# A change to a kernel

A Trainium2 kernel in Tile. Each change is traced through the code before it is run; then its result is given, and at the end why.

## The inputs

From the reference program:

~~~python
D_MODEL = 1024
BATCH = 1
SEQ = 512
DEPTH = 2
N_EVEN = (DEPTH + 1) // 2
N_ODD = DEPTH // 2
EPS = 1e-6
NEG = -1e30
TINY = 1e-30
Q_BLOCK = 128
D_FF = 2816
NUM_BUCKETS = 32
MAX_DISTANCE = 2048
N_BIAS_COLS = 16
MLA_HEADS = 8
MLA_Q_RANK = 256
MLA_KV_RANK = 128
MLA_NOPE = 64
MLA_ROPE = 32
MLA_V = 64
MLA_QK_DIM = MLA_NOPE + MLA_ROPE
ROPE_THETA = 10000.0
DIL_PATTERNS = ((128, 1), (512, 4), (2048, 16))
DIL_HEADS_PER_GROUP = 4
DIL_HEADS = DIL_HEADS_PER_GROUP * len(DIL_PATTERNS)
DIL_HEAD_DIM = 64
DIL_BIAS_COL0 = 0
SWA_HEADS = 8
SWA_KV_HEADS = 2
SWA_HEAD_DIM = 64
SWA_WINDOW = 128
SWA_BIAS_COL0 = 0
NSA_HEADS = 8
NSA_KV_HEADS = 2
NSA_HEAD_DIM = 64
NSA_CMP_LEN = 32
NSA_CMP_STRIDE = 16
NSA_CMP_HIDDEN = 128
NSA_SLC_BLOCK = 64
NSA_TOP_N = 16
NSA_WINDOW = 512
NSA_FORCE = 1e6
NSA_BIAS_COL0 = 8
AB_MLA_COLS = MLA_Q_RANK + MLA_KV_RANK + MLA_ROPE
AB_DIL_COLS = 3 * DIL_HEADS * DIL_HEAD_DIM
AB_IN = AB_MLA_COLS + AB_DIL_COLS
CD_IN = CD_SWA_COLS + CD_NSA_COLS
~~~

The reference program's inputs, by name, type and shape:

~~~text
x: float32 [1, 512, 1024]
rel_bias: float32 [32, 16]
ffn1_norm: float32 [2, 1024]
ffn1_w_gate: float32 [2, 1024, 2816]
ffn1_w_up: float32 [2, 1024, 2816]
ffn1_w_down: float32 [2, 2816, 1024]
mix_norm: float32 [2, 1024]
ffn2_norm: float32 [2, 1024]
ffn2_w_gate: float32 [2, 1024, 2816]
ffn2_w_up: float32 [2, 1024, 2816]
ffn2_w_down: float32 [2, 2816, 1024]
ab_w_in: float32 [1, 1024, 2720]
mla_q_a_norm: float32 [1, 256]
mla_w_q_b: float32 [1, 256, 768]
mla_kv_a_norm: float32 [1, 128]
mla_w_kv_b: float32 [1, 128, 1024]
mla_q_norm: float32 [1, 96]
mla_k_norm: float32 [1, 96]
dil_q_norm: float32 [1, 64]
dil_k_norm: float32 [1, 64]
ab_w_out: float32 [1, 768, 1024]
cd_w_in: float32 [1, 1024, 2072]
swa_q_norm: float32 [1, 64]
swa_k_norm: float32 [1, 64]
swa_sinks: float32 [1, 8]
nsa_q_norm: float32 [1, 64]
nsa_k_norm: float32 [1, 3, 64]
nsa_cmp_pos: float32 [1, 2, 32, 64]
nsa_cmp_w1: float32 [1, 2, 2048, 128]
nsa_cmp_w2: float32 [1, 2, 128, 64]
cd_w_out: float32 [1, 1024, 1024]
~~~

## The kernel

This version passes the check below. Parts that the changes do not touch are left out, as marked.

~~~python
import math
from contextlib import ExitStack
import numpy as np
import concourse.bass as bass
import concourse.tile as tile
from concourse import mybir
F32 = mybir.dt.float32
F32R = mybir.dt.float32r
I32 = mybir.dt.int32
AF = mybir.ActivationFunctionType
OP = mybir.AluOpType
AX = mybir.AxisListType
T = 512
D = 1024
KT = D // 128
FF = 2816
NF = FF // 128
HF = NF // 2
EPS = 1e-6
CONSTS = ("perm", "imask", "cs", "rgain", "lgain", "dgain", "mgain", "sgain", "ngain", "sinks", "cpos", "cw2", "cbig", "cok")
NORMS = 6
NB, NCOL = 32, 16
BIG = 1e30
EDGES = list(range(1, 17)) + [math.ceil(16 * 128 ** (k / 16)) for k in range(1, 16)]
FAMS = {"F0": (256, (0, 4), 1, 0, 128, 1),
        "F1": (128, (4, 8), 4, 0, 127, 1),
        "F2": (128, (8, 12), 4, 0, 124, 4),
        "F3": (256, (0, 8), 1, 0, 127, 1),
        "F4": (512, (8, 16), 1, 0, 511, 1)}
UNITS = {"x": 8, "xm": 16, "z": 26, "o": 8, "qk": 4, "e": 9, "t": 3, "h": 2, "b": 5}
BANKS = {"s": 2, "t": 2, "o": 1, "q": 1, "f": 2}
TERMS = ((0, 0), (1, 0), (0, 1))
ORDER0 = """a10 p0 a00 a01 a11 a20 a03 a21 h0 !a13 p1 s10 a02 !h1 !h2 !h3 h4 !s00 a12 a23 s02 !h5 !s11 a22 !h6
            !s12 s01 h7 !o00 o01 o10 !o11"""
SCALE_F, SCALE_D, SCALE_T, SCALE_W = "vgvg", "gavv", "ggav", "avgv"
SQUARE = "ggva"
PARTS0 = [1, 0], [3, 4, 5, 2]
ORDER1 = """c q0 C n S0 q1 !v D0 s00 u0 !s01 !u1 W0 s02 s03 w00 !S1 !W1 w01 w02 !w03 s10 !D1 s11 !w10 w11 s12
            !s13 w12 w13"""
PARTS1 = [5, 4], [2, 6], [1, 0, 3, 7]
def nat(x, i):
    return x[:, i * 128:(i + 1) * 128]
def res(x, i):
    return x.rearrange("p (s a) -> p a s", a=4)[:, i, :]
class Trunk:
    def __init__(self, ctx, tc, A):
        self.tc, self.nc, self.A = tc, tc.nc, A
        self.pu = ctx.enter_context(tc.tile_pool(name="pu", bufs=1))
        self.pw = ctx.enter_context(tc.tile_pool(name="pw", bufs=1))
        self.pc = ctx.enter_context(tc.tile_pool(name="pc", bufs=1))
        self.sm = ctx.enter_context(tc.tile_pool(name="sm", bufs=1))
        self.pd = ctx.enter_context(tc.tile_pool(name="pd", bufs=1, space=bass.MemoryType.DRAM))
        self.pp = ctx.enter_context(tc.tile_pool(name="pp", bufs=1, space=bass.MemoryType.PSUM))
        nc, c = self.nc, self.pc
        self.on = {"v": nc.vector, "g": nc.gpsimd}
        self.gn = c.tile([128, NORMS, KT], F32, name="gn")
        nc.sync.dma_start(self.gn, A["gains"])
        self.ones = c.tile([128, 128], F32, name="ones")
        nc.vector.memset(self.ones, 1.0)
        self.onesr = c.tile([128, 128], F32R, name="onesr")
        nc.vector.tensor_copy(self.onesr, self.ones)
    def load_consts(self):
        for n in CONSTS:
            t = self.pc.tile(list(self.A[n].shape), F32, name=n)
            setattr(self, n, t)
            self.nc.sync.dma_start(t, self.A[n])
    def consts(self):
        nc, c = self.nc, self.pc
        self.identr = c.tile([128, 128], F32R, name="identr")
        nc.vector.tensor_copy(self.identr, self.ident)
        for t, v in ((self.dgain, -0.125), (self.mgain, -96 ** -0.5)):
            nc.vector.tensor_scalar(t[:, 0:1], t[:, 0:1], t[:, 1:2], v, OP.mult, OP.mult)
        for t, k in ((self.sgain, 1), (self.ngain, 3)):
            for j in range(1, k + 1):
                nc.vector.tensor_scalar(t[:, j:j + 1], t[:, j:j + 1], t[:, 0:1], -0.125, OP.mult, OP.mult)
        nc.vector.tensor_scalar(self.sinks[:, 1], self.sinks[:, 0], -1.0, None, OP.mult)
    def u(self, tag, name, dt=F32):
        return self.pu.tile([128, 512], dt, name=name, tag=tag, bufs=UNITS[tag])
    def ps(self, tag, name, dt=F32):
        return self.pp.tile([128, 512], dt, name=name, tag=tag, bufs=BANKS[tag])
    def small(self, shape, name, bufs=2):
        return self.sm.tile(shape, F32, name=name, tag=name, bufs=bufs)
    def mid(self, shape, name):
        return self.sm.tile(shape, F32, name=name, tag="mid", bufs=4)
    def ahead(self, mark):
        return self.tc.high_priority(offset=self.tc.cur_priority - mark)
    def emit(self, order, steps):
        mark = self.mark = self.tc.cur_priority
        for name in order.split():
            step, *args = steps[name.strip("!")[0]], *map(int, name.strip("!")[1:])
            if name[0] == "!":
                with self.ahead(mark):
                    step(*args)
            else:
                step(*args)
    def load(self, src):
        a, b = src.shape[1:]
        raw = self.pw.tile([128, a * b], F32, name="raw", tag="raw", bufs=3)
        self.nc.sync.dma_start(raw, src.rearrange("p a b -> p (a b)"))
        return raw
    def weight_parts(self, n):
        return (self.pw.tile([128, n], F32R, name="w" + t, tag="w" + t, bufs=2) for t in ("hi", "lo"))
    def weight(self, src):
        a, b = src.shape[1:]
        raw = self.load(src)
        hi, lo = self.weight_parts(a * b)
        with self.tc.high_priority(offset=1000):
            self.split(raw, hi, lo)
        return tuple(t.rearrange("p (a b) -> p a b", a=a) for t in (hi, lo))
    def parts(self, src):
        raw, r = self.load(src), []
        n = src.shape[2]
        for i in range(src.shape[1]):
            h, l = (self.u("e", "wp", F32R)[:, :n] for _ in range(2))
            self.split(raw[:, i * n:i * n + n], h, l)
            r.append((h, l))
        return r
    def weights(self, src, per):
        r = []
        for a0 in range(0, src.shape[1], per):
            a1 = min(a0 + per, src.shape[1])
            h, l = self.weight(src[:, a0:a1])
            r += [(h[:, i], l[:, i]) for i in range(a1 - a0)]
        return r
    def mm3(self, p, terms):
        for n, (w, x) in enumerate(terms):
            self.nc.tensor.matmul(p, lhsT=w, rhs=x, start=n == 0, stop=n == len(terms) - 1)
    def split(self, src, hi, lo, scale=None):
        nc = self.nc
        if scale is None:
            nc.scalar.copy(hi, src)
            nc.vector.tensor_tensor(lo, src, hi.bitcast(F32), OP.subtract)
        else:
            nc.scalar.activation(hi, src, AF.Copy, scale=scale)
            nc.vector.scalar_tensor_tensor(lo, src, scale, hi.bitcast(F32), OP.mult, OP.subtract)
    def norm_tile(self, j, d, spill=False, squares=True):
        nc = self.nc
        x = self.x[d]
        if spill:
            nc.sync.dma_start(self.xd[d], x)
        hi, lo = self.u("xm", "xh", F32R), self.u("xm", "xl", F32R)
        self.split(x, hi, lo, self.gn[:, j, d:d + 1])
        self.xg.append((hi, lo))
        if squares:
            self.squares(d)
    def squares(self, d):
        nc, x = self.nc, self.x[d]
        if d == 0:
            self.sq = self.u("z", "sqa")
            nc.scalar.activation(self.sq, x, AF.Square)
        else:
            t = self.u("z", "sqt")
            nc.scalar.activation(t, x, AF.Square)
            nc.gpsimd.tensor_tensor(self.sq, self.sq, t, OP.add)
    def norm_scale(self, *sels):
        nc = self.nc
        sels = sels or (nat,)
        p, n = self.ps("q", "pss"), 4 * len(sels)
        for k in range(n):
            nc.tensor.matmul(p[:, k:k + 1], lhsT=sels[k // 4](self.sq, k % 4), rhs=self.ones[:, 0:1],
                             start=True, stop=True)
        r = self.small([128, n], "rms%d" % n)
        self.rsq(r, p[:, 0:n], D)
        return r
    def rsq(self, r, ss, n, s=None):
        nc = self.nc
        m = self.small(list(r.shape), "rsm")
        if s is None:
            nc.vector.tensor_scalar(m, ss, 1.0 / n, EPS, OP.mult, OP.add)
            self.rsqrt(r, m)
            return
        by = lambda x: x.rearrange("p (a b) -> p a b", a=4)
        sb = s[:, :, None].to_broadcast([128, 4, r.shape[1] // 4])
        nc.vector.tensor_tensor(by(m), by(ss), sb, OP.mult)
        nc.vector.tensor_tensor(by(m), by(m), sb, OP.mult)
        nc.vector.tensor_scalar(m, m, 1.0 / n, EPS, OP.mult, OP.add)
        self.rsqrt(r, m)
        nc.vector.tensor_tensor(by(r), by(r), sb, OP.mult)
    def rsqrt(self, r, m, t=None):
        nc = self.nc
        t = self.small(list(r.shape), "rst") if t is None else t
        nc.vector.tensor_scalar(r.bitcast(I32), m.bitcast(I32), -0.5, float(0x5F3759DF), OP.mult, OP.add)
        for _ in range(3):
            nc.vector.tensor_tensor(t, r, r, OP.mult)
            nc.vector.scalar_tensor_tensor(t, t, -0.5, m, OP.mult, OP.mult)
            nc.vector.scalar_tensor_tensor(r, t, 1.5, r, OP.add, OP.mult)
    def norm_wide(self):
        nc = self.nc
        h, l = self.u("z", "sqh", F32R), self.u("z", "sql", F32R)
        self.split(self.sq, h, l)
        p = self.ps("q", "pss")
        self.mm3(p, [(self.onesr, h), (self.onesr, l)])
        rb, m, t = (self.u("z", "rb") for _ in range(3))
        nc.vector.tensor_scalar(m, p, 1.0 / D, EPS, OP.mult, OP.add)
        self.rsqrt(rb, m, t)
        return rb
# ... lines 197 to 251 left out
    def load_x(self):
        nc = self.nc
        self.x, self.xg = [], []
        self.xd = [self.pd.tile([128, T], F32, name="xd%d" % d, tag="xd%d" % d) for d in range(KT)]
        w, starts = [], [0, 1, 2, 4, 6]
        for d in range(KT):
            if d % 4 == 0:
                raw = self.pw.tile([128, 1024], F32, name="raw", tag="raw", bufs=3)
# ... lines 260 to 270 left out
        self.ident = self.pc.tile([128, 128], F32, name="ident")
# ... lines 272 to 275 left out
    def bias_build(self):
        nc = self.nc
        rel = self.pc.tile([NCOL, NB], F32, name="rel")
        nc.sync.dma_start(rel, self.A["rel"])
        self.load_consts()
        yield
        self.consts()
        v = [self.u("z", "v" + n)[:NCOL, :min(c + 127, T)] for n, (c, *_) in FAMS.items()]
        full = v[-1]
        nc.gpsimd.tensor_scalar(rel, rel, -1.0, None, OP.mult)
        nc.gpsimd.tensor_copy(full[:, 496:512], rel[:, 16:32])
        for n in range(16, NB):
            lo, hi = EDGES[n - 1], min(EDGES[n], T) if n < NB - 1 else T
            if lo < hi:
                nc.gpsimd.tensor_copy(full[:, T - hi:T - lo], rel[:, NB - 1 - n:NB - n].to_broadcast([NCOL, hi - lo]))
        for t, (c, _, dist, d0, d1, step) in list(zip(v, FAMS.values()))[:-1]:
            nc.gpsimd.memset(t, BIG)
            nc.gpsimd.tensor_copy(t[:, c - 1 - d1:c - d0:step],
                                  full[:, T - 1 - d1 * dist:T - d0 * dist:step * dist])
        yield
        self.bias = {}
        for (name, (c, cols, *_)), t in zip(FAMS.items(), v):
            n = cols[1] - cols[0]
            if name == "F4":
                yield
                yield
            dr = self.bias[name] = self.pd.tile([n, 128, c + 127], F32, name="d" + name, tag="d" + name)
            for h in range(0, n, 4):
                hs, w = slice(cols[0] + h, cols[0] + h + 4), t.shape[1]
                nc.scalar.dma_start(dr[h:h + 4, :, :w], t[hs, None, :].to_broadcast([4, 128, w]))
                if w < c + 127:
                    nc.scalar.dma_start(dr[h:h + 4, :, w:], v[1][hs, None, 128:].to_broadcast([4, 128, 127]))
                yield
    def bias_load(self, name, h0, n, dst):
        dr = self.bias[name]
        c = FAMS[name][0]
        m = c + 127
        src = bass.AP(tensor=dr.tensor, offset=dr.offset + h0 * 128 * m + 127,
                      ap=[[m - 1, 128], [128 * m, n], [1, c]])
        with self.tc.high_priority(offset=self.tc.cur_priority - self.mark):
            self.nc.sync.dma_start(dst.rearrange("p (h c) -> p h c", c=c), src)
    def proj(self, src, sel, emit, tags="ff"):
        n = src.shape[2]
        banks = [self.ps(t, "pz") for t in tags]
        if len(banks) == 2:
            ps = [banks[i // 2][:, (i % 2) * 256:(i % 2) * 256 + n] for i in range(4)]
        else:
            ps = [b[:, :n] for b in banks]
        per = 1024 // n
        w = []
        for k0 in range(0, KT, per):
            ks = range(k0, min(k0 + per, KT))
            w += [(ks, self.weight(src[:, ks[0]:ks[-1] + 1]))]
        for ks, wt in w:
            for i in range(4):
                for k in ks:
                    for a, b in TERMS:
                        first = k == 0 and a == b and (i % 2 == 0 or len(banks) == 4)
                        self.nc.tensor.matmul(ps[i], lhsT=sel(self.xg[k][b], i), rhs=wt[a][:, k - ks[0]], start=first,
                                              stop=k == KT - 1 and b == 1, skip_group_check=True)
        for i in range(4):
            emit(i, ps[i])
    def head_norm(self, zs, dst=None, r=None):
        nc = self.nc
        h, w = zs[0].shape[1:]
        s = r
        rf = self.small([128, 4 * h], "hr", 3)
        r = rf.rearrange("p (a b) -> p a b", a=4)
        for i, z in enumerate(zs):
            t = self.u("h", "sq")
            tv = t[:, :h * w].rearrange("p (a b) -> p a b", a=h)
            if SQUARE[i] == "a":
                nc.scalar.activation(tv, z, AF.Square)
            else:
                self.on[SQUARE[i]].tensor_tensor(tv, z, z, OP.mult)
            nc.vector.tensor_reduce(r[:, i], tv, AX.X, OP.add)
        self.rsq(rf, rf, w, s)
        for i, z in enumerate(zs):
            if dst is None:
                nc.vector.tensor_tensor(z, z, r[:, i, :, None].to_broadcast([128, h, w]), OP.mult)
            else:
                nc.vector.tensor_tensor(dst[i], z[:, :, None, :].to_broadcast([128, h, 2, w]),
                                        r[:, i, :, None, None].to_broadcast([128, h, 2, w]), OP.mult)
    def transposes(self, p, blocks):
        for o, s in blocks:
            self.nc.tensor.transpose(p[:o[0], o[1]:o[1] + 128], s,
                                     self.identr if s.dtype == F32R else self.ident)
    def copy(self, dst, src, scale=None):
        nc = self.nc
        if scale is None:
            nc.scalar.copy(dst, src)
        else:
            nc.scalar.activation(dst, src, AF.Copy, scale=scale)
    def scores(self, sp, s, nbias, st, ss, init=3e38):
        nc = self.nc
        nc.vector.tensor_tensor_reduce(s, sp, nbias, 1.0, init, OP.add, OP.min, st)
        nc.scalar.activation(s, s, AF.Exp, bias=st, scale=-1.0, accum_out=ss)
    def qk(self, d, q, terms, start, cols):
        for n, (a, b) in enumerate(terms):
            self.nc.tensor.matmul(d, lhsT=a[:, q * 128:(q + 1) * 128], rhs=b[:, cols[0]:cols[1]],
                                  start=start and n == 0, stop=n == len(terms) - 1, skip_group_check=True)
    def full_scores(self, terms, bias):
        st, ss = self.small([128, 4], "st", 4), self.small([128, 4], "ss", 4)
        b2, b1, b0 = (self.ps("s", "s%d" % n) for n in range(3))
        dst = [b0[:, 0:256], b0[:, 256:512], b1[:, :384], b2]
        u0, u1, u2 = (self.u("e", "e%d" % n) for n in range(3))
        e = [u0[:, 0:128], u0[:, 256:512], u1[:, :384], u2]
# ... lines 383 to 390 left out
    def scale_rows(self, e, w, how):
        nc = self.nc
        if how == "a":
            nc.scalar.activation(e, e, AF.Copy, scale=w)
        else:
            self.on[how].tensor_scalar(e, e, w, 1.0, OP.mult, OP.mult)
    def pt(self, blocks, tag="t"):
        p = self.ps("t", "pt")
        self.transposes(p, [((128, n * 128), v) for n, v in enumerate(blocks)])
        t = self.u(tag, "th")
        n = len(blocks) * 128
        self.copy(t[:, :n], p[:, :n])
        return t
    def pv(self, o, v, t, start, stop):
        self.nc.tensor.matmul(o, lhsT=v, rhs=t, start=start, stop=stop, skip_group_check=True)
# ... lines 406 to 416 left out
    def band_pv(self, o, v, e, last):
        blk = lambda j, i: e[i][:, 128:256] if i == j else e[i][:, 0:128]
        a = self.pt([blk(0, 0), blk(0, 1), blk(1, 1), blk(1, 2)])
        self.pv(o[:, 0:256], v[0], a[:, 0:256], True, False)
        self.pv(o[:, 128:384], v[1], a[:, 256:512], False, False)
        b = self.pt([blk(2, 2), blk(2, 3), blk(3, 3)])
        self.pv(o[:, 256:512], v[2], b[:, 0:256], False, False)
        self.pv(o[:, 384:512], v[3], b[:, 256:384], False, last)
    def band_scores(self, terms, bias, st, ss, init=3e38, tag="e"):
        banks = [self.ps("s", "s0"), self.ps("s", "s1")]
        us = [self.u(tag, "e0"), self.u(tag, "e1")]
# ... lines 428 to 439 left out
        return e
    def tile_scores(self, terms, bias, st, ss):
        nc = self.nc
        p, u = self.ps("s", "s0"), self.u("xm", "e0")
# ... lines 444 to 451 left out
        uv = u.rearrange("p (i k) -> p i k", i=4)
        nc.gpsimd.tensor_tensor(uv, uv, mx[:, :, None].to_broadcast([128, 4, 128]), OP.add)
        nc.scalar.activation(u, u, AF.Exp, scale=-1.0)
        nc.vector.tensor_reduce(ss, uv, AX.X, OP.add)
        return e
    def out_projs(self, name, parts, f, nj):
        for n, ids in enumerate(parts):
            self.out_proj(self.A[name + str(n)], [f[k] for k in ids], nj if n == len(parts) - 1 else None, n == 0)
    def out_proj(self, src, feats, nj, reload=False):
        self.xg = []
        nf = len(feats)
        for d in range(KT):
            w = self.weights(src[d], nf)
            p = self.ps("f", "py")
            self.mm3(p, [(w[f][a], feats[f][b]) for f in range(nf) for a, b in TERMS])
            if reload:
                self.x[d] = self.u("x", "x")
                self.nc.sync.dma_start(self.x[d], self.xd[d])
            self.nc.vector.tensor_tensor(self.x[d], p, self.x[d], OP.add)
            if nj is not None:
                self.norm_tile(nj, d)
    def feature(self, o, tag):
        h, l = self.u(tag, "oh", F32R), self.u(tag, "ol", F32R)
        self.split(o, h, l)
        return h, l
    def mix0(self, nj):
        nc, A = self.nc, self.A
        two = lambda x, i: x[i // 2][:, (i % 2) * 256:(i % 2) * 256 + 256]
        zm = [self.u("z", "zm") for _ in range(4)]
        self.proj(A["abl"], nat, lambda i, p: self.copy(zm[i][:, :416], p), "sstt")
        rr = self.norm_scale(nat, res)
        r = rr[:, 0:4], rr[:, 4:8]
        lat = self.latents(zm, r[0])
        zq, zv, qk = [[None] * 4 for _ in range(3)], [[None] * 2 for _ in range(3)], {}
        def chunk(g, n):
            z, v = zq[g], zv[g]
            if n == 0:
                z[:] = [self.u("z", "zqk") for _ in range(4)]
            if n == 2:
                v[:] = [self.u("z", "zv") for _ in range(2)]
            f = lambda i: two(v, i) if n == 2 else z[i][:, 256 * n:256 * n + 256]
            s = r[g > 0]
            self.proj(A["ab%d" % (3 * g + n)], res if g else nat,
                      lambda i, p: nc.scalar.activation(f(i), p, AF.Copy, scale=s[:, i:i + 1] if n == 2 else 1.0))
            if n == 1:
                self.head_norm([t.rearrange("p (h e) -> p h e", h=8) for t in z], r=s)
        def turned(g):
            for pr in range(2):
                for n in range(2):
                    p, t = self.ps("q", "pt"), self.u("z", "qkt")
                    o = 256 * n + 128 * pr
                    self.transposes(p, [((128, i * 128), zq[g][i][:, o:o + 128]) for i in range(4)])
                    self.copy(t, p, self.dgain[:, 0:1] if n else None)
                    qk[g, pr, n] = t
        preps, f, po = [], {}, {}
        sc = [{}, {}]
        def head(h):
            self.latent_head(lat, preps[h // 4], h % 4, po, "o", f, h // 2)
        self.emit(ORDER0, {
            "a": lambda g, n: chunk(g, n) if n < 3 else turned(g),
            "p": lambda n: preps.append(self.latent_prep(lat, n)),
            "h": head,
            "s": lambda pr, g: self.dil_scores(qk, pr, g, sc[pr]),
            "o": lambda pr, e: self.dil_out(zv, pr, e, sc[pr], f, 4 + pr)})
        self.out_projs("abo", PARTS0, f, nj)
    def dil_scores(self, qk, pr, g, sc):
        if g == 0:
            sc["al"] = self.small([128, 4, 2, 3, 2], "al")
            sc["sp"] = self.small([128, 8, 4], "sp")
        b = self.u("b", "b0")
        self.bias_load("F%d" % g, 2 * pr, 2, b if g == 0 else b[:, 0:256])
        al, sp = sc["al"], sc["sp"]
        q, k = qk[g, pr, 0], qk[g, pr, 1]
        for e in range(2):
            es = slice(64 * e, 64 * e + 64)
            if g == 0:
                sc[g, e] = self.band_scores([(q[es], k[es])], b[:, e * 256:e * 256 + 256],
                                            [al[:, i, 0, 0, e:e + 1] for i in range(4)],
                                            [al[:, i, 1, 0, e:e + 1] for i in range(4)], tag="xm")
            else:
                n = 2 * (g - 1) + e
                sc[g, e] = self.tile_scores([(q[es], k[es])], b[:, e * 128:e * 128 + 128], sp[:, n], sp[:, 4 + n])
    def dil_out(self, zv, pr, e, sc, out, n):
        nc = self.nc
        if e == 0:
            sc["w"] = self.dil_weights(sc["al"], sc["sp"])
            sc["o"] = self.ps("o", "po")
        dd, wp = sc["w"]
        val = lambda g, i: zv[g][i // 2][:, (i % 2) * 256 + pr * 128 + e * 64:
                                         (i % 2) * 256 + pr * 128 + e * 64 + 64]
        oe = sc["o"][64 * e:64 * e + 64]
        for i in range(4):
            x = sc[0, e][i]
            self.scale_rows(x[:, 128:256] if i == 0 else x, dd[:, i, 0, e:e + 1], SCALE_D[i])
        self.band_pv(oe, [val(0, i) for i in range(4)], sc[0, e], False)
        for g in (1, 2):
            for i in range(4):
                self.scale_rows(sc[g, e][i], wp[:, i, (g - 1) * 2 + e:(g - 1) * 2 + e + 1], SCALE_T[i])
            t = self.pt(sc[g, e])
            for i in range(4):
                self.pv(oe.rearrange("p (s a) -> p a s", a=4)[:, i], val(g, i),
                        t[:, i * 128:(i + 1) * 128], False, g == 2 and i == 3)
        if e:
            out[n] = self.feature(sc["o"], "z")
    def dil_weights(self, al, sp):
# ... lines 557 to 573 left out
        nc.vector.tensor_tensor(se, dd, al[:, :, 1], OP.mult)
        nc.vector.tensor_reduce(mm, se.rearrange("p i g e -> p i e g"), AX.X, OP.add)
        nc.vector.reciprocal(mm, mm)
        nc.vector.tensor_tensor(dd, dd, mm[:, :, None, :].to_broadcast([128, 4, 3, 2]), OP.mult)
        p = self.ps("q", "pst")
        for a in range(4):
            nc.tensor.matmul(p[:, a * 16:a * 16 + 16], lhsT=self.perm[:, 1, a],
                             rhs=dd[:, :, 1:3, :].rearrange("p i g e -> p i (g e)"),
                             start=a == 0, stop=a == 3, skip_group_check=True)
        wm = self.mid([128, 4, 4, 4], "wm")
        nc.vector.tensor_tensor(wm, p[:, :64].rearrange("p (a i n) -> p a i n", a=4, i=4),
                                mk[:, None, :, None].to_broadcast([128, 4, 4, 4]), OP.mult)
        wp = self.small([128, 4, 4], "wp")
        nc.vector.tensor_reduce(wp, wm.rearrange("p a i n -> p a n i"), AX.X, OP.add)
        return dd, wp
    def latents(self, zm, r):
        nc, A = self.nc, self.A
        lat = []
        for n, o in enumerate((0, 128, 256)):
            p = self.ps("s", "plt")
            self.transposes(p, [((128, i * 128), zm[i][:, o:o + 128]) for i in range(4)])
            h, l = self.u("z", "lth", F32R), self.u("z", "ltl", F32R)
            self.split(p, h, l, self.lgain[:, n:n + 1])
            lat.append((h, l))
        ss = self.small([128, 4, 2], "lss", 1)
        zr, ssr = self.small([128, 4, 32], "zr", 1), self.small([128, 4], "lssr", 1)
        for i in range(4):
            for n, v in enumerate((zm[i][:, 0:256], zm[i][:, 256:384])):
                t = self.u("t", "sq")
                nc.vector.scalar_tensor_tensor(t[:, :v.shape[1]], v, (1.0, 2.0)[n], v, OP.mult, OP.mult,
                                               accum_out=ss[:, i, n:n + 1])
            nc.vector.tensor_scalar(zr[:, i], zm[i][:, 384:416], r[:, i:i + 1], None, OP.mult)
        rl = self.small([128, 4, 2], "lr", 1)
        self.rsq(*(x.rearrange("p a b -> p (a b)") for x in (rl, ss)), 256, r)
        t = self.mid([128, 4, 32], "krs")
        nc.vector.tensor_tensor(t, zr, zr, OP.mult)
        nc.vector.tensor_reduce(ssr, t, AX.X, OP.add)
        tab = self.u("z", "tab").rearrange("p (n s i e) -> p n s i e", n=2, s=2, i=4)
        for n in range(2):
            for s in range(2):
                nc.vector.tensor_tensor(tab[:, n, s], self.cs[:, s],
                                        self.rgain[:, n, s, None, :].to_broadcast([128, 4, 32]), OP.mult)
        kr = self.small([128, 4, 32], "kr", 1)
        kt = self.mid([128, 4, 32], "krt")
        nc.vector.tensor_tensor(kr, zr, tab[:, 1, 0], OP.mult)
        nc.vector.tensor_tensor(kt[:, :, 0:16], zr[:, :, 16:32], tab[:, 1, 1, :, 0:16], OP.mult)
        nc.vector.tensor_tensor(kt[:, :, 16:32], zr[:, :, 0:16], tab[:, 1, 1, :, 16:32], OP.mult)
        nc.vector.tensor_tensor(kr, kr, kt, OP.add)
        cmask = self.u("z", "cmask")
        nc.sync.dma_start(cmask, A["cmask"])
        return lat, tab, kr, ssr, rl, cmask
    def latent_prep(self, lt, half):
        nc, A = self.nc, self.A
        lat, tab, kr, ssr, rl, _ = lt
        by = lambda x, a, w: x.rearrange("p (a h e) -> p a h e", a=a, e=w)
        wq, wkv = self.parts(A["qb"][half]), self.parts(A["kvb"][half])
        qn, kn, vv = ([self.u(t, n) for _ in range(2)] for t, n in (("x", "qn"), ("x", "kn"), ("z", "vv")))
        qr, kx = self.u("x", "qr"), self.u("x", "kx")
        qrv, kxv = by(qr, 4, 32), by(kx, 4, 32)
        s8, r8 = self.small([128, 4, 8], "ms"), self.small([128, 4, 8], "mr")
        def squares(src, dst):
            t = self.u("h", "sq")
            nc.scalar.activation(t, src, AF.Square)
            nc.vector.tensor_reduce(dst, t.rearrange("p (a h e) -> p a h e", a=dst.shape[1], h=4), AX.X, OP.add)
        for i in range(4):
            pq, pk = self.ps("s", "pq"), self.ps("t", "pk")
            self.mm3(pq[:, :384], [(nat(lat[k][b], i), wq[k][a]) for k in range(2) for a, b in TERMS])
            self.mm3(pk, [(nat(lat[2][b], i), wkv[0][a]) for a, b in TERMS])
            pqv = pq[:, :384].rearrange("p (h e) -> p h e", h=4)
            hs = slice((i % 2) * 256, (i % 2) * 256 + 256)
            rq, rk = rl[:, i, 0:1], rl[:, i, 1:2]
            nc.scalar.activation(qn[i // 2][:, hs].rearrange("p (h e) -> p h e", h=4), pqv[:, :, :64], AF.Copy, scale=rq)
            nc.vector.tensor_scalar(qrv[:, i], pqv[:, :, 64:], rq, None, OP.mult)
            nc.scalar.activation(kn[i // 2][:, hs], pk[:, :256], AF.Copy, scale=rk)
            nc.vector.tensor_scalar(vv[i // 2][:, hs], pk[:, 256:], rk, None, OP.mult)
            if i % 2:
                squares(qn[i // 2], s8[:, i - 1:i + 1, :4])
                squares(kn[i // 2], s8[:, i - 1:i + 1, 4:])
        m = self.mid([128, 4, 4], "msr")
        squares(qr, m)
        t = self.u("h", "rt")
        tv = by(t, 4, 32)
        bc = lambda s, a, b: tab[:, 0, s, :, None, a:b].to_broadcast([128, 4, 4, b - a])
        nc.gpsimd.tensor_tensor(tv[:, :, :, 0:16], qrv[:, :, :, 16:32], bc(1, 0, 16), OP.mult)
        nc.gpsimd.tensor_tensor(tv[:, :, :, 16:32], qrv[:, :, :, 0:16], bc(1, 16, 32), OP.mult)
        nc.vector.tensor_tensor(qrv, qrv, bc(0, 0, 32), OP.mult)
        nc.vector.tensor_tensor(s8[:, :, :4], s8[:, :, :4], m, OP.add)
        nc.vector.tensor_tensor(s8[:, :, 4:], s8[:, :, 4:], ssr[:, :, None].to_broadcast([128, 4, 4]), OP.add)
        sf, rf = (x.rearrange("p i h -> p (i h)") for x in (s8, r8))
        self.rsq(rf, sf, 96)
        nc.vector.tensor_tensor(qrv, qrv, tv, OP.add)
        nc.vector.tensor_tensor(qrv, qrv, r8[:, :, :4, None].to_broadcast([128, 4, 4, 32]), OP.mult)
        nc.vector.tensor_tensor(kxv, kr[:, :, None, :].to_broadcast([128, 4, 4, 32]),
                                r8[:, :, 4:, None].to_broadcast([128, 4, 4, 32]), OP.mult)
        for o, z in ((0, qn), (4, kn)):
            for n in range(2):
                v = by(z[n], 2, 64)
                self.on["vvgg"[n + o // 2]].tensor_tensor(v, v, r8[:, 2 * n:2 * n + 2, o:o + 4, None].to_broadcast([128, 2, 4, 64]),
                                        OP.mult)
        return (qn, qr), (kn, kx), vv
    def latent_head(self, lt, prep, h, po, tag, out, n):
        nc = self.nc
        cmask = lt[-1]
        e = h % 2
        qk = []
        for j in range(2):
            z, x = prep[j]
            p, t = self.ps("q", "pqt"), self.u("qk", "qt")[:96]
            for i in range(4):
                o, c = (i % 2) * 256 + h * 64, slice(i * 128, (i + 1) * 128)
                nc.tensor.transpose(p[:64, c], z[i // 2][:, o:o + 64], self.ident)
                nc.tensor.matmul(p[64:96, c], lhsT=x[:, i * 128 + h * 32:i * 128 + h * 32 + 32], rhs=self.ident,
                                 start=True, stop=True, skip_group_check=True)
            self.copy(t, p[:96], None if j else self.mgain[:, 0:1])
            qk.append(t)
        vv = prep[2]
        ex, sm = self.full_scores([qk], cmask)
        rs = self.small([128, 4], "rs")
        nc.vector.reciprocal(rs, sm)
        if e == 0:
            po["o"] = self.ps("o", "po")
        self.full_pv(po["o"][64 * e:64 * e + 64],
                     [vv[i // 2][:, (i % 2) * 256 + h * 64:(i % 2) * 256 + h * 64 + 64] for i in range(4)],
                     ex, rs, True, True)
        if e:
            out[n] = self.feature(po["o"], tag)
    def mix1(self, nj):
        nc, A = self.nc, self.A
        gate = self.small([128, 4, 24], "gate", 1)
        two = lambda z: [z[i // 2][:, (i % 2) * 256:(i % 2) * 256 + 256] for i in range(4)]
        def part(n, scaled=False):
            z = two([self.u("z", "zp") for _ in range(2)])
            self.proj(A["cd%d" % n], nat,
                      lambda i, p: nc.scalar.activation(z[i], p, AF.Copy, scale=r[:, i:i + 1] if scaled else 1.0))
            return z
        def heads(z):
            self.head_norm([t.rearrange("p (h e) -> p h e", h=4) for t in z], r=r)
            return z
        zk = two([self.u("z", "zp") for _ in range(2)])
        def emit(i, p):
            nc.scalar.copy(zk[i], p[:, :256])
            nc.vector.tensor_copy(gate[:, i], p[:, 256:280])
# ... lines 716 to 719 left out
        nc.scalar.activation(gate, gate, AF.Exp, scale=-1.0)
        nc.vector.tensor_scalar(gate, gate, 1.0, None, OP.add)
        nc.vector.reciprocal(gate, gate)
        gates = gate.rearrange("p i (h b) -> p i h b", b=3)
        zq, zw, wk, wv, nv, zc, f, S = {}, {}, [], [], [], [], {}, {}
        def compress_in():
            zc.extend(self.u("z", "zc") for _ in range(4))
            self.proj(A["cd0"], nat, lambda i, p: nc.scalar.activation(
                zc[i].rearrange("p (h a e) -> p h a e", h=4, a=2),
                p.rearrange("p (h e) -> p h e", h=4)[:, :, None, :].to_broadcast([128, 4, 2, 64]),
                AF.Copy, scale=r[:, i:i + 1]))
        def sel_in(g):
            st = [self.stack(zq[g][i]) for i in range(4)]
            ks = [self.key_t(nk, 2 * b + g, self.ngain[:, 2 + b:3 + b]) for b in range(2)]
            S["n", g] = ks, [self.stack_t(st, h, "qk") for h in range(4)]
        def win_in(g):
            st = [self.stack(zw[g][i]) for i in range(4)]
            k = self.key_t(wk, g, self.sgain[:, 1:2])
            S["w", g] = k, [self.stack_t(st, h, "z") for h in range(4)]
        def kv():
            wv.extend(part(5, True))
            wk.extend(self.keys([z[:, 0:128] for z in wv], 2))
        self.emit(ORDER1, {
            "q": lambda g: zq.update({g: heads(part((2, 6)[g]))}),
            "u": lambda g: zw.update({g: heads(part((4, 7)[g]))}),
            "v": lambda: nv.extend(part(3, True)),
            "n": kv,
            "c": compress_in,
            "C": lambda: S.update({"cmp": self.compress(zc)}),
            "D": lambda g: S.update({("c", g): self.compressed(g, S["n", g][1], gates, S["cmp"])}),
            "S": sel_in,
            "W": win_in,
            "s": lambda g, h: self.selected(g, h, S, nv, gates, S["cmp"] if h % 2 else None, "oz"[g], f, 4 + 2 * g + h // 2),
            "w": lambda g, h: self.window(g, h, S["w", g], wv, S, "oz"[g], f, 2 * g + h // 2)})
        self.out_projs("cdo", PARTS1, f, nj)
    def keys(self, zs, h, r=None):
        kd = [self.u("z", "kd") for _ in range(4)]
        self.head_norm([z.rearrange("p (h e) -> p h e", h=h) for z in zs],
                       [t[:, :h * 128].rearrange("p (h a e) -> p h a e", h=h, a=2) for t in kd], r)
        return kd
    def compress(self, zc):
        nc, A = self.nc, self.A
# ... lines 762 to 832 left out
    def stack(self, z):
        s = self.u("x", "qst", F32R)
        v = s.rearrange("p (h a e) -> p h a e", h=4, a=2)
        self.split(z.rearrange("p (h e) -> p h e", h=4), v[:, :, 0], v[:, :, 1])
        return s
    def stack_t(self, st, h, tag):
        p = self.ps("q", "pqt", F32R)
        self.transposes(p, [((128, i * 128), st[i][:, h * 128:(h + 1) * 128]) for i in range(4)])
        q = self.u(tag, "qst", F32R)
        self.nc.scalar.copy(q, p.bitcast(F32))
        return q
    def key_t(self, kd, n, gain):
        p = self.ps("q", "pkt")
        self.transposes(p, [((128, i * 128), kd[i][:, n * 128:(n + 1) * 128]) for i in range(4)])
        h, l = self.u("z", "kth", F32R), self.u("z", "ktl", F32R)
        self.split(p, h, l, gain)
        return h, l
    def compressed(self, g, qs, gates, cmp):
# ... lines 851 to 864 left out
        nc.scalar.activation(e, e, AF.Exp, scale=-1.0)
# ... lines 866 to 871 left out
        return self.pt([e[:, i * 128:(i + 1) * 128] for i in range(4)], "z")
    def selected(self, g, h, S, zv, gates, cmp, tag, out, n):
        nc = self.nc
        ks, qs = S["n", g]
# ... lines 876 to 910 left out
def pack_ffn(gate, up, down):
    g = gate.reshape(KT, 128, NF, 128).transpose(2, 1, 0, 3)
    u = up.reshape(KT, 128, NF, 128).transpose(2, 1, 0, 3)
    d = down.reshape(2, HF, 128, KT, 128).transpose(0, 3, 2, 1, 4)
    return np.concatenate([g, u], -1), d
def pack(i):
    A = {}
# ... lines 918 to 925 left out
    gains = [i[n][l] for l in range(2) for n in ("ffn1_norm", "mix_norm", "ffn2_norm")]
    A["gains"] = np.stack(gains).reshape(NORMS, KT, 128).transpose(2, 0, 1)
    A["ident"] = np.eye(128, dtype=np.float32)
    f32 = np.float32
    A["rel"] = i["rel_bias"][::-1].T
    p = np.arange(128)
    A["cmask"] = np.where(384 + p[:, None] - np.arange(512)[None, :] >= 0, 0.0, BIG).astype(f32)
    pm = np.zeros((128, 2, 4, 128), f32)
    for a in range(4):
        pm[:, 0, a] = 4 * (p[:, None] % 32) + a == p[None, :]
        pm[:, 1, a] = pm[:, 0, a].T
    A["perm"] = pm
    A["imask"] = (p[:, None] // 32 == np.arange(4)[None, :]).astype(f32)
    inv = (10000.0 ** (-np.arange(16) / 16)).astype(f32)
    ang = (np.arange(T, dtype=f32)[:, None] * inv[None, :]).astype(np.float64)
    cs = np.stack([np.concatenate([np.cos(ang), np.cos(ang)], 1), np.concatenate([-np.sin(ang), np.sin(ang)], 1)])
    A["cs"] = cs.astype(f32).reshape(2, 4, 128, 32).transpose(2, 0, 1, 3)
    w = i["ab_w_in"][0]
    A["abl"] = w[:, :416].reshape(KT, 128, 416).transpose(1, 0, 2)
    for g in range(3):
        for t in range(3):
            o = 416 + 768 * t + 256 * g
            A["ab%d" % (3 * g + t)] = w[:, o:o + 256].reshape(KT, 128, 256).transpose(1, 0, 2)
    A["qb"] = i["mla_w_q_b"][0].reshape(2, 128, 2, 384).transpose(2, 1, 0, 3)
    kv = i["mla_w_kv_b"][0].reshape(128, 2, 4, 2, 64).transpose(1, 0, 3, 2, 4)
    A["kvb"] = kv.reshape(2, 128, 1, 512)
    A["lgain"] = np.concatenate([i["mla_q_a_norm"][0], i["mla_kv_a_norm"][0]]).reshape(3, 128).T
    qg, kg = i["mla_q_norm"][0], i["mla_k_norm"][0]
    one = np.ones(32, f32)
    A["mgain"] = np.stack([np.concatenate([qg[:64], one]), np.concatenate([kg[:64], one])], 1)
    rg = np.stack([np.stack([v[64:], np.concatenate([v[80:], v[64:80]])]) for v in (qg, kg)])
    A["rgain"] = np.broadcast_to(rg, (128, 2, 2, 32))
    A["dgain"] = np.stack([np.tile(i["dil_q_norm"][0], 2), np.tile(i["dil_k_norm"][0], 2)], 1)
    wo = i["ab_w_out"][0].reshape(6, 128, KT, 128).transpose(2, 1, 0, 3)
    A["abo"] = [wo[:, :, k] for k in PARTS0]
    w = i["cd_w_in"][0]
    o = np.cumsum([0, 512, 128, 128, 512] + [128] * 6 + [24])
    sq, sk, sv, nq, kc, vc, ks, vs, kw, vw, ng = (w[:, o[n]:o[n + 1]] for n in range(11))
    for n, t in enumerate(([kc, vc], [ks, kw, ng], [nq[:, :256]], [vs, vw], [sq[:, :256]], [sk, sv], [nq[:, 256:]],
                           [sq[:, 256:]])):
        t = np.concatenate(t, 1)
        A["cd%d" % n] = t.reshape(KT, 128, t.shape[1]).transpose(1, 0, 2)
    A["sgain"] = np.stack([np.tile(i[n][0], 2) for n in ("swa_q_norm", "swa_k_norm")], 1)
    A["ngain"] = np.stack([np.tile(v, 2) for v in (i["nsa_q_norm"][0], *i["nsa_k_norm"][0])], 1)
# ... lines 970 to 983 left out
def build(tc, A, out):
    with ExitStack() as ctx:
        t = Trunk(ctx, tc, A)
        w0 = t.load_x()
        t.ffn(0, 1, setup=t.bias_build(), spill=True, w0=w0)
        t.mix0(2)
        t.ffn(1, 3)
        t.ffn(2, 4, spill=True)
        t.mix1(5)
        t.ffn(3, None, out)
def kernel(**inputs):
# ... lines 995 to 998 left out
    A = {k[3:]: nc.dram_tensor(k, v.shape, mybir.dt.from_np(v.dtype), kind="ExternalInput").ap()
         for k, v in arrays.items()}
    out = nc.dram_tensor("out_y", (128, KT, T), F32, kind="ExternalOutput").ap()
# ... lines 1002 to 1007 left out
~~~

## The check

Each version is built for the chip and then run in the instruction-level simulator with its race detector on. The run must end, and the outputs must be finite and agree with the reference within bounds. A version can fail by a data race, a semaphore race, a deadlock, NaN or inf, wrong values, a read of memory that it has not written, or a refusal by the build. The simulator fills memory that was never written with NaN and refuses most reads of bytes that still belong to an earlier tile. Tile gives a tile its slot at its first write; tiles of one tag take their slots in the order in which the code first writes them, while other ready work may be reordered; a deadlock over slots is found when the kernel is built. The race detector takes semaphore waits and drains, with what follows from them, as order. Queue order serves between TensorE's matmuls and transposes, except in the row-tile case below; on another engine it does not order a compute instruction's write after an earlier compute instruction's read, whatever the distance. It also counts as data races, when nothing orders them, two engines on one PSUM bank and 32-partition quadrant, reads included; two matmuls from different row tiles of one tiling mode into one bank and quadrant; and two Pool instructions in which different Q7 cores both read or both write the same 16 partitions, the cores being counted from each operand's start partition. A wait on an engine's compute instruction covers its earlier compute instructions. Most reads of SBUF or PSUM bytes last written under another tensor's name are refused, padding included.

## Change 1, to the kernel above

~~~diff
--- before.py
+++ after.py
@@ -1,5 +1,5 @@
 import math
-from contextlib import ExitStack
+from contextlib import ExitStack, nullcontext
 import numpy as np
 import concourse.bass as bass
 import concourse.tile as tile
@@ -30,8 +30,7 @@
 UNITS = {"x": 8, "xm": 16, "z": 26, "o": 8, "qk": 4, "e": 9, "t": 3, "h": 2, "b": 5}
 BANKS = {"s": 2, "t": 2, "o": 1, "q": 1, "f": 2}
 TERMS = ((0, 0), (1, 0), (0, 1))
-ORDER0 = """a10 p0 a00 a01 a11 a20 a03 a21 h0 !a13 p1 s10 a02 !h1 !h2 !h3 h4 !s00 a12 a23 s02 !h5 !s11 a22 !h6
-            !s12 s01 h7 !o00 o01 o10 !o11"""
+ORDER0 = """a10 p0 a00 a20 a01 h0 !a11 a12 a02 !h1 !h2 !h3 p1 s10 h4 !s00 a21 s02 !h5 !s11 !h6 !s12 s01 h7 !o00 o01 o10 !o11"""
 SCALE_F, SCALE_D, SCALE_T, SCALE_W = "vgvg", "gavv", "ggav", "avgv"
 SQUARE = "ggva"
 PARTS0 = [1, 0], [3, 4, 5, 2]
@@ -293,19 +292,20 @@
             nc.gpsimd.tensor_copy(t[:, c - 1 - d1:c - d0:step],
                                   full[:, T - 1 - d1 * dist:T - d0 * dist:step * dist])
         yield
-        self.bias = {}
+        self.bias, rows = {}, {}
         for (name, (c, cols, *_)), t in zip(FAMS.items(), v):
-            n = cols[1] - cols[0]
-            if name == "F4":
-                yield
-                yield
-            dr = self.bias[name] = self.pd.tile([n, 128, c + 127], F32, name="d" + name, tag="d" + name)
-            for h in range(0, n, 4):
-                hs, w = slice(cols[0] + h, cols[0] + h + 4), t.shape[1]
-                nc.scalar.dma_start(dr[h:h + 4, :, :w], t[hs, None, :].to_broadcast([4, 128, w]))
-                if w < c + 127:
-                    nc.scalar.dma_start(dr[h:h + 4, :, w:], v[1][hs, None, 128:].to_broadcast([4, 128, 127]))
-                yield
+            n, w, hs = cols[1] - cols[0], t.shape[1], slice(*cols)
+            self.bias[name] = self.pd.tile([n, 128, c + 127], F32, name="d" + name, tag="d" + name)
+            rows[name] = self.pd.tile([n, c + 127], F32, name="r" + name, tag="r" + name)
+            nc.gpsimd.dma_start(rows[name][:, :w], t[hs])
+            if w < c + 127:
+                nc.gpsimd.dma_start(rows[name][:, w:], v[1][hs, 128:])
+        yield
+        for name, (c, cols, *_) in FAMS.items():
+            for h in range(cols[1] - cols[0]):
+                nc.gpsimd.dma_start(self.bias[name][h], rows[name][h:h + 1].to_broadcast([128, c + 127]))
+                if h % 2:
+                    yield
     def bias_load(self, name, h0, n, dst):
         dr = self.bias[name]
         c = FAMS[name][0]
@@ -358,8 +358,8 @@
                                         r[:, i, :, None, None].to_broadcast([128, h, 2, w]), OP.mult)
     def transposes(self, p, blocks):
         for o, s in blocks:
-            self.nc.tensor.transpose(p[:o[0], o[1]:o[1] + 128], s,
-                                     self.identr if s.dtype == F32R else self.ident)
+            self.turn = self.nc.tensor.transpose(p[:o[0], o[1]:o[1] + 128], s,
+                                                 self.identr if s.dtype == F32R else self.ident)
     def copy(self, dst, src, scale=None):
         nc = self.nc
         if scale is None:
@@ -466,7 +466,10 @@
             self.mm3(p, [(w[f][a], feats[f][b]) for f in range(nf) for a, b in TERMS])
             if reload:
                 self.x[d] = self.u("x", "x")
-                self.nc.sync.dma_start(self.x[d], self.xd[d])
+                load = self.nc.sync.dma_start(self.x[d], self.xd[d])
+                if self.hold is not None:
+                    self.tc.add_manual_dep(load.ins, self.hold.ins.name, mybir.DependencyInfo(
+                        mybir.DependencyClass.NoSync, mybir.DependencyReason.SCHED_ONLY), reason="room")
             self.nc.vector.tensor_tensor(self.x[d], p, self.x[d], OP.add)
             if nj is not None:
                 self.norm_tile(nj, d)
@@ -482,19 +485,19 @@
         rr = self.norm_scale(nat, res)
         r = rr[:, 0:4], rr[:, 4:8]
         lat = self.latents(zm, r[0])
-        zq, zv, qk = [[None] * 4 for _ in range(3)], [[None] * 2 for _ in range(3)], {}
-        def chunk(g, n):
-            z, v = zq[g], zv[g]
-            if n == 0:
-                z[:] = [self.u("z", "zqk") for _ in range(4)]
-            if n == 2:
-                v[:] = [self.u("z", "zv") for _ in range(2)]
-            f = lambda i: two(v, i) if n == 2 else z[i][:, 256 * n:256 * n + 256]
-            s = r[g > 0]
-            self.proj(A["ab%d" % (3 * g + n)], res if g else nat,
-                      lambda i, p: nc.scalar.activation(f(i), p, AF.Copy, scale=s[:, i:i + 1] if n == 2 else 1.0))
-            if n == 1:
-                self.head_norm([t.rearrange("p (h e) -> p h e", h=8) for t in z], r=s)
+        zq, zv, qk = {}, {}, {}
+        def queries_keys(g):
+            z = zq[g] = [self.u("z", "zqk") for _ in range(4)]
+            self.proj(A["abqk%d" % g], res if g else nat, lambda i, p: nc.scalar.copy(z[i], p), "ttff")
+            self.head_norm([t.rearrange("p (h e) -> p h e", h=8) for t in z], r=r[g > 0])
+        def values(g):
+            gs = (1, 2) if g else (0,)
+            for k in gs:
+                zv[k] = [self.u("z", "zv") for _ in range(2)]
+            def emit(i, p):
+                for n, k in enumerate(gs):
+                    nc.scalar.activation(two(zv[k], i), p[:, 256 * n:256 * n + 256], AF.Copy, scale=r[g > 0][:, i:i + 1])
+            self.proj(A["abv%d" % g], res if g else nat, emit, "ttff" if g else "ff")
         def turned(g):
             for pr in range(2):
                 for n in range(2):
@@ -505,11 +508,14 @@
                     qk[g, pr, n] = t
         preps, f, po = [], {}, {}
         sc = [{}, {}]
+        def prep(n):
+            with self.tc.issue_after(self.turned_last) if n else nullcontext():
+                preps.append(self.latent_prep(lat, n))
         def head(h):
             self.latent_head(lat, preps[h // 4], h % 4, po, "o", f, h // 2)
         self.emit(ORDER0, {
-            "a": lambda g, n: chunk(g, n) if n < 3 else turned(g),
-            "p": lambda n: preps.append(self.latent_prep(lat, n)),
+            "a": lambda g, n: (queries_keys, turned, values)[n](g),
+            "p": prep,
             "h": head,
             "s": lambda pr, g: self.dil_scores(qk, pr, g, sc[pr]),
             "o": lambda pr, e: self.dil_out(zv, pr, e, sc[pr], f, 4 + pr)})
@@ -592,7 +598,7 @@
         for n, o in enumerate((0, 128, 256)):
             p = self.ps("s", "plt")
             self.transposes(p, [((128, i * 128), zm[i][:, o:o + 128]) for i in range(4)])
-            h, l = self.u("z", "lth", F32R), self.u("z", "ltl", F32R)
+            h, l = self.u("o", "lth", F32R), self.u("o", "ltl", F32R)
             self.split(p, h, l, self.lgain[:, n:n + 1])
             lat.append((h, l))
         ss = self.small([128, 4, 2], "lss", 1)
@@ -627,63 +633,53 @@
         lat, tab, kr, ssr, rl, _ = lt
         by = lambda x, a, w: x.rearrange("p (a h e) -> p a h e", a=a, e=w)
         wq, wkv = self.parts(A["qb"][half]), self.parts(A["kvb"][half])
-        qn, kn, vv = ([self.u(t, n) for _ in range(2)] for t, n in (("x", "qn"), ("x", "kn"), ("z", "vv")))
-        qr, kx = self.u("x", "qr"), self.u("x", "kx")
-        qrv, kxv = by(qr, 4, 32), by(kx, 4, 32)
+        q, k = ([self.u("x", n) for _ in range(4)] for n in ("lq", "lk"))
+        heads = lambda x: x[:, :384].rearrange("p (h e) -> p h e", h=4)
+        vv, qr = [self.u("z", "vv") for _ in range(2)], self.u("z", "qr")
+        qrv = by(qr, 4, 32)
         s8, r8 = self.small([128, 4, 8], "ms"), self.small([128, 4, 8], "mr")
-        def squares(src, dst):
-            t = self.u("h", "sq")
-            nc.scalar.activation(t, src, AF.Square)
-            nc.vector.tensor_reduce(dst, t.rearrange("p (a h e) -> p a h e", a=dst.shape[1], h=4), AX.X, OP.add)
+        def squares(src, scale, dst):
+            t = self.u("h", "sq")[:, :src.shape[1]]
+            nc.scalar.activation(t, src, AF.Square, scale=scale)
+            nc.vector.tensor_reduce(dst, t.rearrange("p (h e) -> p h e", h=4), AX.X, OP.add)
         for i in range(4):
             pq, pk = self.ps("s", "pq"), self.ps("t", "pk")
             self.mm3(pq[:, :384], [(nat(lat[k][b], i), wq[k][a]) for k in range(2) for a, b in TERMS])
             self.mm3(pk, [(nat(lat[2][b], i), wkv[0][a]) for a, b in TERMS])
-            pqv = pq[:, :384].rearrange("p (h e) -> p h e", h=4)
+            pqv, pkv = heads(pq), pk[:, :256].rearrange("p (h e) -> p h e", h=4)
             hs = slice((i % 2) * 256, (i % 2) * 256 + 256)
             rq, rk = rl[:, i, 0:1], rl[:, i, 1:2]
-            nc.scalar.activation(qn[i // 2][:, hs].rearrange("p (h e) -> p h e", h=4), pqv[:, :, :64], AF.Copy, scale=rq)
+            nc.scalar.activation(heads(q[i])[:, :, :64], pqv[:, :, :64], AF.Copy, scale=rq)
             nc.vector.tensor_scalar(qrv[:, i], pqv[:, :, 64:], rq, None, OP.mult)
-            nc.scalar.activation(kn[i // 2][:, hs], pk[:, :256], AF.Copy, scale=rk)
+            squares(pq[:, :384], rq, s8[:, i, :4])
+            nc.scalar.activation(heads(k[i])[:, :, :64], pkv, AF.Copy, scale=rk)
             nc.vector.tensor_scalar(vv[i // 2][:, hs], pk[:, 256:], rk, None, OP.mult)
-            if i % 2:
-                squares(qn[i // 2], s8[:, i - 1:i + 1, :4])
-                squares(kn[i // 2], s8[:, i - 1:i + 1, 4:])
-        m = self.mid([128, 4, 4], "msr")
-        squares(qr, m)
-        t = self.u("h", "rt")
-        tv = by(t, 4, 32)
+            squares(pk[:, :256], rk, s8[:, i, 4:])
+        tv = by(self.u("h", "rt"), 4, 32)
         bc = lambda s, a, b: tab[:, 0, s, :, None, a:b].to_broadcast([128, 4, 4, b - a])
         nc.gpsimd.tensor_tensor(tv[:, :, :, 0:16], qrv[:, :, :, 16:32], bc(1, 0, 16), OP.mult)
         nc.gpsimd.tensor_tensor(tv[:, :, :, 16:32], qrv[:, :, :, 0:16], bc(1, 16, 32), OP.mult)
         nc.vector.tensor_tensor(qrv, qrv, bc(0, 0, 32), OP.mult)
-        nc.vector.tensor_tensor(s8[:, :, :4], s8[:, :, :4], m, OP.add)
         nc.vector.tensor_tensor(s8[:, :, 4:], s8[:, :, 4:], ssr[:, :, None].to_broadcast([128, 4, 4]), OP.add)
         sf, rf = (x.rearrange("p i h -> p (i h)") for x in (s8, r8))
         self.rsq(rf, sf, 96)
         nc.vector.tensor_tensor(qrv, qrv, tv, OP.add)
-        nc.vector.tensor_tensor(qrv, qrv, r8[:, :, :4, None].to_broadcast([128, 4, 4, 32]), OP.mult)
-        nc.vector.tensor_tensor(kxv, kr[:, :, None, :].to_broadcast([128, 4, 4, 32]),
-                                r8[:, :, 4:, None].to_broadcast([128, 4, 4, 32]), OP.mult)
-        for o, z in ((0, qn), (4, kn)):
-            for n in range(2):
-                v = by(z[n], 2, 64)
-                self.on["vvgg"[n + o // 2]].tensor_tensor(v, v, r8[:, 2 * n:2 * n + 2, o:o + 4, None].to_broadcast([128, 2, 4, 64]),
-                                        OP.mult)
-        return (qn, qr), (kn, kx), vv
+        for i in range(4):
+            for n, (z, x) in enumerate(((q, qrv[:, i]), (k, kr[:, i, None, :].to_broadcast([128, 4, 32])))):
+                v = heads(z[i])
+                r = r8[:, i, 4 * n:4 * n + 4, None]
+                nc.vector.tensor_tensor(v[:, :, 64:], x, r.to_broadcast([128, 4, 32]), OP.mult)
+                self.hold = self.on["vg"[n]].tensor_tensor(v[:, :, :64], v[:, :, :64], r.to_broadcast([128, 4, 64]), OP.mult)
+        return q, k, vv
     def latent_head(self, lt, prep, h, po, tag, out, n):
         nc = self.nc
         cmask = lt[-1]
         e = h % 2
         qk = []
         for j in range(2):
-            z, x = prep[j]
             p, t = self.ps("q", "pqt"), self.u("qk", "qt")[:96]
-            for i in range(4):
-                o, c = (i % 2) * 256 + h * 64, slice(i * 128, (i + 1) * 128)
-                nc.tensor.transpose(p[:64, c], z[i // 2][:, o:o + 64], self.ident)
-                nc.tensor.matmul(p[64:96, c], lhsT=x[:, i * 128 + h * 32:i * 128 + h * 32 + 32], rhs=self.ident,
-                                 start=True, stop=True, skip_group_check=True)
+            self.transposes(p, [((96, i * 128), prep[j][i][:, h * 96:(h + 1) * 96]) for i in range(4)])
+            self.turned_last = self.turn.ins
             self.copy(t, p[:96], None if j else self.mgain[:, 0:1])
             qk.append(t)
         vv = prep[2]
@@ -739,6 +735,7 @@
         def kv():
             wv.extend(part(5, True))
             wk.extend(self.keys([z[:, 0:128] for z in wv], 2))
+        self.hold = None
         self.emit(ORDER1, {
             "q": lambda g: zq.update({g: heads(part((2, 6)[g]))}),
             "u": lambda g: zw.update({g: heads(part((4, 7)[g]))}),
@@ -942,10 +939,11 @@
     A["cs"] = cs.astype(f32).reshape(2, 4, 128, 32).transpose(2, 0, 1, 3)
     w = i["ab_w_in"][0]
     A["abl"] = w[:, :416].reshape(KT, 128, 416).transpose(1, 0, 2)
+    cols = lambda t, g: w[:, 416 + 768 * t + 256 * g:][:, :256]
+    lay = lambda *v: np.concatenate(v, 1).reshape(KT, 128, -1).transpose(1, 0, 2)
     for g in range(3):
-        for t in range(3):
-            o = 416 + 768 * t + 256 * g
-            A["ab%d" % (3 * g + t)] = w[:, o:o + 256].reshape(KT, 128, 256).transpose(1, 0, 2)
+        A["abqk%d" % g] = lay(cols(0, g), cols(1, g))
+    A["abv0"], A["abv1"] = lay(cols(2, 0)), lay(cols(2, 1), cols(2, 2))
     A["qb"] = i["mla_w_q_b"][0].reshape(2, 128, 2, 384).transpose(2, 1, 0, 3)
     kv = i["mla_w_kv_b"][0].reshape(128, 2, 4, 2, 64).transpose(1, 0, 3, 2, 4)
     A["kvb"] = kv.reshape(2, 128, 1, 512)
~~~

### Trace

1. The diff in order.
- Import: `nullcontext`.
- `ORDER0`: reordered; the second digit of `a` now means 0 queries and keys, 1 turned, 2 values.
- `bias_build`: DRAM tiles `rF0..rF4`, bias writes moved to the Pool queue, new yields.
- `transposes`: keeps `self.turn`.
- `out_proj`: a NoSync edge from the reload to `self.hold`.
- `mix0`: `chunk` becomes `queries_keys` and `values`, with PSUM tags "ttff" ("ff" for `abv0`); `prep` wraps p1 in `issue_after`.
- `latents`: six `lat` tiles move from "z" to "o".
- `latent_prep`: eight "x" tiles with heads of 96 columns, `qr` in "z", squares taken from PSUM.
- `latent_head`: one 96-row transpose per block.
- `mix1`: `self.hold = None`.
- `pack`: `abqk0..2`, `abv0`, `abv1`.

2. Does the new order define before use? It runs a10, p0, a00, a20, a01, h0, a11, a12, a02, h1, h2, h3, p1, s10, h4, s00, a21, s02, and so on. Query and key projections precede their turns: a10 before a11, a00 before a01, a20 before a21. `s10` and `s00` need turn 0; `s02` follows a21; `s11` follows a11. There is no a22, but `gs = (1, 2) if g else (0,)` makes a12 fill `zv[1]` and `zv[2]`. All values precede `o00`.

3. Bias shapes. F0 has n=4, w=255, rows [4,255], and no tail. F4 has n=8, w=min(639,512)=512; its tail is `v[1][hs, 128:]`, 255-128=127 columns, matching `rows[name][:, 512:]`. The source is F1's tile on partitions 8 to 15. It was set whole by `memset(t, BIG)`, and its copy fills only columns 0 to 127, so the tail is BIG. Every byte of each row tile is written.

4. Are row reads ordered after row writes? One Pool queue alone would not suffice: the Trainium skill's DMA page says that two DMAs on an engine are unordered and the completion semaphore must be awaited. The rows are pool tiles, so the dependency from `rows[name][h:h+1]` to both writes is tracked and becomes a wait. Each `self.bias[name][h]` gets all 128 rows. `bias_load` reads through `dr.tensor` as it did, with the same layout.

5. Is the generator run to its end? Old yields: 1+1, then 1+1+1+2+4, 11 in all. New: three, then 28 heads at one per two, 17. The consumer is in `ffn`, left out. NF is 22, but the number of advances is not printed, so this stays a residual risk.

6. Projection banks. `abqk` has n=512 and four banks t,t,f,f; `per`=2, so each weight piece is 2*512=1024 columns, the size that n=256 with per=4 already used. `first` holds for k=0, term (0,0), in each of four separate banks, so each group clears only its own bank. `abv0` with "ff" shares banks by pairs, and only even i starts; odd i finds cleared bits and overwrites. Each bank is evacuated before its tag's next tile.

7. Packing: `cols(t, g)` begins at 416+768t+256g. `lay(cols(0,g), cols(1,g))` puts queries in 0:256 and keys in 256:512, which is what `turned` reads with `o = 256*n + 128*pr`. `abv1` places groups 1 and 2 at `256*n`, as `emit` reads them; both use `res` and `r[1]`.

8. Latent values. `squares(pq[:, :384], rq, ...)` computes Square(rq*x) and reduces 96 columns per head, replacing the former 64 plus 32 sum, still before rotation. Keys reduce 64 and then add `ssr`. Columns 0:64 of a head come from ACT and are scaled in place; 64:96 come first from VectorE out of `qrv` or `kr` times `r8`. All 384 columns are written before `prep[j][i][:, h*96:(h+1)*96]`. GpSimd touches only SBUF here. Two readers of pq's bank, ACT and VectorE, are a collision if loose, but Tile serializes same-bank pairs.

9. Transpose shape: [128,96] gives p[:96, 128 columns], four blocks per bank, float32, with `self.ident`. The separate matmul into rows 64:96 is gone, and `self.copy(t, p[:96])` reads only written rows.

10. "x" slots: eight. p0 takes q0,k0,...,q3,k3, after the spilled residual's readers. p1 takes eight again, needing h0 to h3's transposes done. Could p1's matmuls sit ahead of those on TensorE? `issue_after(self.turned_last)` puts each behind h3's last transpose. Those transposes need "q" banks and "qk" slots, which earlier copies and scores free, never p1.

11. "o" slots: eight. `lat` holds 6 and h1's feature takes 2, so 8 are full. h3's feature needs slots 9 and 10, which free only when p1's `mm3` has read `lat`. Does p1 wait for that feature? It needs "s" and "t" banks (freed by h3's scores and copies), "x" (freed by h3's transposes), "e", and "z". None needs the feature. The "o" PSUM bank stays held by h3's result, and its next taker is h4, which comes after p1. So there is a chain, p1, feature 1, h4, and no loop. Features 2 and 3 fill the remaining four `lat` slots: 8 in all.

12. "e": p1's parts use 4+2=6 and a head uses 3; 9 slots fit. "z" at p1: `tab` and `cmask` 2, old `vv` 2, `zqk` of group 2 4, turned 0 and 1 8, `zv` 6, giving 22; new `vv` 2 and `qr` 1 give 25 of 26. Before a21, `tab`, `qr` and old `vv` leave: 21, then 4 turned tiles give 25. The earlier peak, a02, is 22.

13. `self.hold`: set in `latent_prep`, which runs before `out_projs` in `mix0`; `mix1` sets None before its own. The reloads then cannot take "x" slots before p1's tiles, whose last writer is the hold. No later p1 instruction depends on a reload, so the edge closes no cycle. The call matches the `add_manual_dep(from_inst, to_inst.name, ...)` form; whether `SCHED_ONLY` exists cannot be read from the printed lines.

14. "xm": 16 slots hold `xg` until the last projection, then 16 score tiles (8 per pair). All projections now precede s10, so none waits behind a score. "h" (2) and "mid" (4) only carry short-lived tiles.

15. Weighing. No certain fault was found. The riskiest new access is h3's feature into "o" while `lat` is still live; it closes because p1's matmuls wait only on h3's transposes through `issue_after`, not on the feature. Second comes the yield count against the unseen `ffn`. A pass is forecast, with deadlock the likeliest alternative.

Verdict before the run: it passes the check (chance of passing: 76 in 100).

### Result

The version passed the check. It also gave the right result on a Trainium2 chip.

## Why change 1 passed

A near version deadlocked:

~~~text
DeadlockException: Deadlock detected!
Tile b0_5061 (needed by I-5062, InstDMACopy from kernel.py::316) is waiting for a slot of tag 'b' of pool 'pu' (bufs=5); all of that tag's slots are held by b0_3978, b0_4540, b0_4718, b0_4817, b0_5029.
Tile e0_3982 (needed by I-3986, InstCustomDveAnt from kernel.py::371) is waiting for a slot of tag 'xm' of pool 'pu' (bufs=16); all of that tag's slots are held by xh_2284, xh_2338, xh_2393, xh_2448, xh_2503, xh_2558, xh_2613, xh_2668, xl_2285, xl_2339, xl_2394, xl_2449, xl_2504, xl_2559, xl_2614, xl_2669.
[cut]
~~~

From that version to this one (the hunks that bear on the fault; 6 others are left out):

~~~diff
--- before.py
+++ after.py
@@ -31,6 +31,5 @@
 BANKS = {"s": 2, "t": 2, "o": 1, "q": 1, "f": 2}
 TERMS = ((0, 0), (1, 0), (0, 1))
-ORDER0 = """a10 p0 a00 a01 a11 a20 a03 a21 h0 !a13 s10 a02 !h1 !h2 !h3 p1 h4 !s00 a12 a23 s02 !h5 !s11 a22 !h6
-            !s12 s01 h7 !o00 o01 o10 !o11"""
+ORDER0 = """a10 p0 a00 a20 a01 h0 !a11 a12 a02 !h1 !h2 !h3 p1 s10 h4 !s00 a21 s02 !h5 !s11 !h6 !s12 s01 h7 !o00 o01 o10 !o11"""
 SCALE_F, SCALE_D, SCALE_T, SCALE_W = "vgvg", "gavv", "ggav", "avgv"
 SQUARE = "ggva"
@@ -483,17 +486,17 @@
         r = rr[:, 0:4], rr[:, 4:8]
         lat = self.latents(zm, r[0])
-        zq, zv, qk = [[None] * 4 for _ in range(3)], [[None] * 2 for _ in range(3)], {}
-        def chunk(g, n):
-            z, v = zq[g], zv[g]
-            if n == 0:
-                z[:] = [self.u("z", "zqk") for _ in range(4)]
-            if n == 2:
-                v[:] = [self.u("z", "zv") for _ in range(2)]
-            f = lambda i: two(v, i) if n == 2 else z[i][:, 256 * n:256 * n + 256]
-            s = r[g > 0]
-            self.proj(A["ab%d" % (3 * g + n)], res if g else nat,
-                      lambda i, p: nc.scalar.activation(f(i), p, AF.Copy, scale=s[:, i:i + 1] if n == 2 else 1.0))
-            if n == 1:
-                self.head_norm([t.rearrange("p (h e) -> p h e", h=8) for t in z], r=s)
+        zq, zv, qk = {}, {}, {}
+        def queries_keys(g):
+            z = zq[g] = [self.u("z", "zqk") for _ in range(4)]
+            self.proj(A["abqk%d" % g], res if g else nat, lambda i, p: nc.scalar.copy(z[i], p), "ttff")
+            self.head_norm([t.rearrange("p (h e) -> p h e", h=8) for t in z], r=r[g > 0])
+        def values(g):
+            gs = (1, 2) if g else (0,)
+            for k in gs:
+                zv[k] = [self.u("z", "zv") for _ in range(2)]
+            def emit(i, p):
+                for n, k in enumerate(gs):
+                    nc.scalar.activation(two(zv[k], i), p[:, 256 * n:256 * n + 256], AF.Copy, scale=r[g > 0][:, i:i + 1])
+            self.proj(A["abv%d" % g], res if g else nat, emit, "ttff" if g else "ff")
         def turned(g):
             for pr in range(2):
@@ -512,5 +515,5 @@
             self.latent_head(lat, preps[h // 4], h % 4, po, "o", f, h // 2)
         self.emit(ORDER0, {
-            "a": lambda g, n: chunk(g, n) if n < 3 else turned(g),
+            "a": lambda g, n: (queries_keys, turned, values)[n](g),
             "p": prep,
             "h": head,
~~~

The likeliest place to break is tag "xm". Its 16 slots hold `xg` (8 chunks, hi and lo), read by every projection, and `dil_scores` puts score tiles into the same tag. A score placed before the last projection needs a slot that only that projection frees.

The new `ORDER0` closes this: `a12 a02` stand before `s10`, and `values` with `gs = (1, 2) if g else (0,)` covers both groups, so no `a22` remains. No projection follows a score, and the 16 score tiles (8 per pair) fit once `xg` is released.

The near version has `s10 a02 ... p1 h4 ... a12 ... a22`. Its message shows e0_3982 waiting for "xm" while all 16 slots hold xh and xl tiles: `xg` awaits later projections. The "b" wait follows: five loaded biases are held and a sixth wants a slot. The rest is cut. The closing link is likely that `s10` holds both "s" banks, `p1` needs them for `pq`, and `a12` and `a22` write "z" tiles after `p1`'s `vv`.

The kernel before the change, which passed, also had `s10` before `a02`, `a12` and `a22`, but `p1` preceded `s10`, which likely protected it (not run separately). The new order puts `p1` before `s10` as well. The slot rule comes from the check's statement of Tile's behaviour and from the message.

The trace in hindsight. The forecast was right. Step 14 holds the deciding reason, "All projections now precede s10, so none waits behind a score", though step 15 ranked the "o" slots as riskier.

Step 3 is false: "F0 has n=4, w=255, rows [4,255]". F0 has c=256, so w = min(383, 512) = 383 and the rows are [4, 383]; 255 is the width of F1 and F2. The conclusion stands, since F0 still needs no tail.

Step 5 rested on the left-out `ffn`; its counts, 11 and 17, are right, and the pass settles that the generator advances far enough. Step 13's doubt about `SCHED_ONLY` is settled by the build. The 8 "o" slots of step 11 and the "z" peak of 25 of 26 in step 12 recount correctly.

To carry over. When a step order is changed and score tiles share a slot tag with a projection's inputs, check that every projection reading those inputs comes before the first score, or that nothing it needs waits behind that score.
